# A change to a kernel

A Trainium2 kernel in Tile. Each change is traced through the code before it is run; then its result is given, and at the end why.

## The inputs

From the reference program:

~~~python
D_MODEL = 1024
BATCH = 1
SEQ = 256
DEPTH = 2
HEAD_DIM = 64
NORM_EPS = 1e-6
GMLP_GROUPS = 8
GMLP_WIDTH = GMLP_GROUPS * HEAD_DIM
GMLP_CHUNK = 128
FOX_HEADS = 8
FOX_WIDTH = FOX_HEADS * HEAD_DIM
FOX_Q_BLOCK = 128
MOBA_HEADS = 8
MOBA_WIDTH = MOBA_HEADS * HEAD_DIM
MOBA_BLOCK = 256
MOBA_TOPK = 3
MOBA_Q_CHUNK = 16
ROPE_THETA = 500000.0
ROPE_DIM = HEAD_DIM // 4
SSM_HEADS = 12
SSM_HEAD_DIM = 64
SSM_WIDTH = SSM_HEADS * SSM_HEAD_DIM
SSM_GROUPS = 2
SSM_STATE = 128
SSM_CONV = 4
SSM_CHUNK = 128
SSM_CONV_DIM = SSM_WIDTH + 2 * SSM_GROUPS * SSM_STATE
N_BRANCH = 4
D_FF = 4 * D_MODEL
IN_SPLITS = (2 * GMLP_WIDTH, 3 * FOX_WIDTH, FOX_HEADS, 3 * MOBA_WIDTH,
             SSM_WIDTH, SSM_CONV_DIM, SSM_HEADS, N_BRANCH * D_MODEL)
IN_COLS = sum(IN_SPLITS)
kernel_name = 'conditioned_hybrid_gmlp_fox_moba_ssd_trunk'
~~~

The reference program's inputs, by name, type and shape:

~~~text
x: float32 [1, 256, 1024]
c: float32 [1, 1024]
ada_w: float32 [2, 1024, 6144]
ada_b: float32 [2, 6144]
norm_mix_w: float32 [2, 1024]
w_in: float32 [2, 1024, 10260]
gmlp_ln_w: float32 [2, 512]
gmlp_ln_b: float32 [2, 512]
gmlp_ws: float32 [2, 8, 128, 128]
gmlp_bs: float32 [2, 8, 128]
fox_f_bias: float32 [2, 8]
ssm_conv_w: float32 [2, 4, 1280]
ssm_conv_b: float32 [2, 1280]
ssm_dt_bias: float32 [2, 12]
ssm_a_log: float32 [2, 12]
ssm_d: float32 [2, 12]
ssm_norm_w: float32 [2, 768]
w_branch_a: float32 [2, 512, 1024]
w_branch_b: float32 [2, 512, 1024]
w_branch_c: float32 [2, 512, 1024]
w_branch_d: float32 [2, 768, 1024]
w_out: float32 [2, 1024, 1024]
norm_mlp_w: float32 [2, 1024]
mlp_w1: float32 [2, 1024, 4096]
mlp_w2: float32 [2, 4096, 1024]
final_norm_w: float32 [1024]
~~~

## The kernel

This version passes the check below. Parts that the changes do not touch are left out, as marked.

~~~python
from contextlib import ExitStack
import concourse.bass as bass
import concourse.tile as tile
from concourse import mybir
from concourse._compat import with_exitstack
F32 = mybir.dt.float32
F32R = mybir.dt.float32r
BF16 = mybir.dt.bfloat16
AF = mybir.ActivationFunctionType
ALU = mybir.AluOpType
AX = mybir.AxisListType
PSUM = bass.MemoryType.PSUM
P = 128
D = 1024
L = 2
NT = 2
KT = 8
EPS = 1e-6
C_U, C_V = 0, 512
C_FQ, C_FK, C_FV, C_FF = 1024, 1536, 2048, 2560
C_MQ, C_MK, C_MV = 2568, 3080, 3592
C_Z, C_DT, C_G = 4104, 6152, 6164
NH = 8
SH = 12
LOOKAHEAD = 3
N_IDLE = 24
(R_SS1, R_NMIX, R_NMLP, R_CW, R_CB, R_SS2, R_SNW, R_LNW, R_LNB) = 0, 16, 24, 32, 72, 82, 98, 104, 108
N_ROWS = 112
K_ID, K_U, K_ROPE, K_SEL, K_MA, K_MB, K_IND, K_C = 0, 128, 256, 320, 340, 341, 342, 362
N_CST = 370
Q_COL, Q_B20, Q_DCOL = 0, N_ROWS, N_ROWS + 20
N_PAR = N_ROWS + 26
Q_W20, Q_ALOG, Q_BSB, Q_WS = 0, 256, 268, 780
N_BIG = 1804
BRANCHES = {"a": (0, 4), "d": (3, 6), "b": (1, 4), "c": (2, 4)}
def stream():
    units = []
    def plan_w(key, src, l, c0, kt0):
        units.append(("w", key, (src, l, kt0 * P, c0)))
    def plan_chunk(key, src, l, c0, nk):
        for k in range(0, nk, 2):
            plan_w(key, src, l, c0, k)
    def ada_list(l, pairs):
        return [("ada", (l, j, k), ("ada_w", l, k * P, j * D)) for pair in pairs for k in range(KT) for j in pair]
    pend = ada_list(0, ((2,), (3, 4), (5,))) + ada_list(1, ((0, 1), (2,), (3, 4), (5,)))
    for l in range(L):
# ... lines 47 to 61 left out
        def plan_branch(br):
            gi, nk = BRANCHES[br]
            for n in range(2):
                plan_chunk((l, f"g{br}{n}"), "w_in", l, C_G + gi * D + 512 * n, KT)
            for n in range(2):
                plan_chunk((l, f"p{br}{n}"), "w_branch_" + br, l, 512 * n, nk)
        for nm, c0 in (("fq", C_FQ), ("fk", C_FK), ("fv", C_FV)):
# ... lines 69 to 71 left out
        for nm, c0 in (("mq", C_MQ), ("mk", C_MK), ("mv", C_MV)):
# ... lines 73 to 79 left out
        for b in range(2, 9):
# ... lines 81 to 83 left out
            if b < 8:
                plan_chunk((l, f"w1{b}"), "mlp_w1", l, 512 * b, KT)
    def weight(key):
        l, nm = key
        if nm[0] == "w":
            return 0.0 if nm in ("w10", "w260", "w270", "w261", "w271") else 1.0
        if nm[0] == "z":
            return 0.0 if key == (0, "z0") else 0.4
        for c, r in (("m", 0.6), ("ga", 0.0), ("gd", 0.0), ("pd", 0.0),
                     ("pa", 0.25), ("gb", 0.45), ("pb", 0.45),
                     ("gc", 0.45), ("pc", 0.45), ("o0", 0.45), ("f", 0.0)):
            if nm.startswith(c):
                return r
        return 0.0
# ... lines 98 to 116 left out
def trunk_kernel(ctx: ExitStack, tc: tile.TileContext, a: dict, out: bass.AP):
    nc = tc.nc
    v, s, g, te = nc.vector, nc.scalar, nc.gpsimd, nc.tensor
    def pool(name, bufs, space=None):
        kw = {"space": space} if space is not None else {}
        return ctx.enter_context(tc.tile_pool(name=name, bufs=bufs, **kw))
    cp = pool("const", 1)
    rp = pool("ring", 6)
    ap_ = pool("act", 1)
    mp = pool("mix", 1)
    sp = pool("small", 2)
# ... lines 128 to 130 left out
    def w2(shape, nm, dt=F32, tag="w2"):
        return mp.tile(shape, dt, tag=tag, bufs=4 if tag == "w2" else 2, name=nm)
    def tok(nm):
        return mp.tile([P, 512], F32, tag="tok", bufs=7, name=nm)
    def gps(nm):
        return pg.tile([P, 512], F32, tag="gemm", name=nm)
    def xps(nm):
        return px.tile([P, 512], F32, tag="mx", name=nm)
    def tps(nm):
        return pt.tile([P, 4, P], F32, tag="tp", name=nm)
    early = ExitStack()
    early.enter_context(tc.manual_schedule())
    idle = mp.tile([P, 512], BF16, tag="w2", bufs=4, name="idle")
    v.memset(idle, 0.0)
    ps = tps("idle").rearrange("p a c -> p (a c)")
    for _ in range(N_IDLE):
        te.matmul(ps, idle[:, 0:P], idle, start=True, stop=True)
    cst = cp.tile([P, N_CST], F32, name="cst")
    s.dma_start(cst, a["cst"])
    ident = cst[:, K_ID:K_ID + P]
    upper = cst[:, K_U:K_U + P]
    rope = cst[:, K_ROPE:K_ROPE + 64].rearrange("p (t c f) -> p t c f", t=2, c=2)
# ... lines 153 to 155 left out
    identb = cp.tile([P, P], BF16, name="identb")
    v.tensor_copy(identb, ident)
    onesr = cp.tile([P, P], F32R, name="onesr")
    v.tensor_scalar(onesr, ident, 0.0, 1.0, op0=ALU.mult, op1=ALU.add)
    ones = onesr.bitcast(F32)
    onesa = cp.tile([80, P], F32R, name="onesa")
    v.tensor_scalar(onesa, ones[:80], mka, None, op0=ALU.mult)
    nhalf = cp.tile([P, 4], F32, name="nhalf")
    v.memset(nhalf, -0.5)
    x = []
    for t in range(NT):
        xt = cp.tile([P, D], F32, name=f"x{t}")
        nc.sync.dma_start(xt, a["x"][0, t * P:(t + 1) * P, :])
        x.append(xt)
    params, mods = {}, {}
    def load_par(l, q):
        par = ap_.tile([P, N_PAR], F32, tag="par", bufs=2, name=f"par{l}")
        q.dma_start(par, a["par"][l])
        params[l] = {"col": par[:, 0:N_ROWS], "b20": par[:, Q_B20:Q_B20 + 20],
                     "dcol": par[:, Q_DCOL:Q_DCOL + 6]}
    def load_big(l, q):
        narrow_ = ap_.tile([P, Q_BSB], F32, tag="w20", bufs=1, name=f"w20_{l}")
        q.dma_start(narrow_, a["big"][l, :, Q_W20:Q_BSB])
        w20 = narrow_[:, 0:Q_ALOG].rearrange("p (k c) -> p k c", k=KT)
        wst = ap_.tile([P, 8, P], F32, tag="wst", bufs=1, name=f"wst{l}")
        q.dma_start(wst.rearrange("p g c -> p (g c)"), a["big"][l, :, Q_WS:N_BIG])
        bsb = ap_.tile([P, 4, P], F32, tag="bsb", bufs=1, name=f"bsb{l}")
        q.dma_start(bsb.rearrange("p g c -> p (g c)"), a["big"][l, :, Q_BSB:Q_WS])
        g.affine_select(wst, wst, pattern=[[0, 8], [1, P]], compare_op=ALU.is_ge, fill=0.0, base=0,
                        channel_multiplier=-1)
        params[l].update(w20=w20, alog=narrow_[:, Q_ALOG:Q_BSB], bsb=bsb, wst=wst)
    def spatial_sum(l):
        col, bsb, wst = params[l]["col"], params[l]["bsb"], params[l]["wst"]
        ps = tps(f"wsum{l}")
        for f in range(4):
            for e in range(2):
                te.matmul(ps[e * 64:(e + 1) * 64, f, :], ones[:, 0:64], wst[:, 2 * f + e, :], start=True, stop=True)
        for f in range(4):
            v.scalar_tensor_tensor(bsb[:, f, :], ps[:, f, :], col[:, R_LNB + f:R_LNB + f + 1], bsb[:, f, :],
                                   op0=ALU.mult, op1=ALU.add)
        return
        yield
# ... lines 198 to 200 left out
    ready, acc, ada0 = {}, {}, {}
    def ada_step(l, j, k, raw):
        if k == 0:
            acc[l, j] = ap_.tile([P, D], F32, tag="acc", bufs=3, name=f"acc{l}{j}")
            v.tensor_scalar(acc[l, j], raw, csil[:, 0:1], None, op0=ALU.mult)
        else:
            v.scalar_tensor_tensor(acc[l, j], raw, csil[:, k:k + 1], acc[l, j], op0=ALU.mult, op1=ALU.add)
        if k == KT - 1 and j in (1, 2, 4, 5):
            start(ada_end(l, j))
    def ada_end(l, j):
# ... lines 211 to 228 left out
        ps = tps(f"ssp{l}{j}").rearrange("p a c -> p (a c)")
# ... lines 230 to 235 left out
        tp = tps(f"sst{l}{j}")
# ... lines 237 to 239 left out
        r0 = R_SS1 if j == 1 else R_SS2
        rn = R_NMIX if j == 1 else R_NMLP
        ab = ap_.tile([P, 16], F32, tag=f"ab{j}", bufs=2, name=f"ab{l}{j}")
# ... lines 243 to 259 left out
    def load_one():
        i = st["d"]
        st["d"] += 1
        kind, key, _ = units[i]
        src = a["wpk"][i]
        if kind == "ada0":
            f, j, k = key
            tag = where0[f % 2][2 * (1 - j) + k // 4]
            raw = (ap_ if tag == "acc" else mp).tile([P, 4, 256], F32, tag=tag, bufs={"acc": 3, "s6": 1}.get(tag, 2),
                                                     name=f"raw{i}")
            nc.sync.dma_start(raw.rearrange("p k c -> p (k c)"), src)
        else:
            raw = rp.tile([P, 1024], F32, tag="raw", bufs=5, name=f"raw{i}")
            nc.sync.dma_start(raw, src)
        ready[i] = raw
    def fetch_one(later=None):
        i = st["f"]
        kind, key, _ = units[i]
        st["f"] += 1
        while st["d"] <= i:
            load_one()
        raw = ready[i]
        if kind == "ada0":
            f, j, k = key
            if f > 1 and j == 1:
                if k == 0:
                    ada0[f, 1] = w2([P, 256], f"ac0{f}")
                for q in range(4):
                    if k + q == 0:
                        v.tensor_scalar(ada0[f, 1], raw[:, q, :], csil[:, 0:1], None, op0=ALU.mult)
                    else:
                        v.scalar_tensor_tensor(ada0[f, 1], raw[:, q, :], csil[:, k + q:k + q + 1], ada0[f, 1],
                                               op0=ALU.mult, op1=ALU.add)
                return
            if k == 0 and (f, 0) not in ada0:
                ada0[f, 0] = tps(f"sh0{f}").rearrange("p a c -> p (a c)") if f else xps("sh00")
            for q in range(4):
                te.matmul(ada0[f, 0][32 * q:32 * q + 32, 256 * j:256 * j + 256], csilb[:, k + q, :], raw[:, q, :],
                          start=k == 0, stop=k == 4)
            return
        if kind == "ada":
            ada_step(*key, raw)
            return
        where = lent.get(i)
        if where is None:
            hi = rp.tile([P, 1024], F32R, tag="hi", bufs=4, name=f"hi{i}")
            lo = rp.tile([P, 1024], F32R, tag="lo", bufs=4, name=f"lo{i}")
        elif where == "qk":
            hi, lo = [mp.tile([P, 1024], F32R, tag="qk", bufs=2, name=f"{w}{i}") for w in ("hi", "lo")]
        elif where in ("s6", "s10"):
            two = mp.tile([P, 2, 1024], F32R, tag=where, bufs=1, name=f"hl{i}")
            hi, lo = two[:, 0, :], two[:, 1, :]
        else:
            tags = ("rr", "rr", "pm", "pm") if where == "rr" else ("pT", "pT", "cb", "state")
            q = [mp.tile([P, 512], F32R, tag=g_, bufs=1 if g_ in ("cb", "state") else 2, name=f"hq{i}{n}")
                 for n, g_ in enumerate(tags)]
            for j in range(2):
                s.copy(q[j], raw[:, 512 * j:512 * j + 512])
                v.tensor_sub(q[2 + j], raw[:, 512 * j:512 * j + 512], q[j].bitcast(F32))
            ready[i] = (q[0:2], q[2:4])
            return
        s.copy(hi, raw)
        if later is None:
            v.tensor_sub(lo, raw, hi.bitcast(F32))
        else:
            later.append(lambda: v.tensor_sub(lo, raw, hi.bitcast(F32)))
        ready[i] = [[w[:, 512 * j:512 * j + 512] for j in range(2)] for w in (hi, lo)]
    def take(key, n):
        got = []
        while len(got) < n:
            i = st["c"]
            if units[i][0] == "w":
                assert units[i][1] == key, (units[i][1], key)
                got.append(i)
            st["c"] += 1
        return got
    def ahead(i, end=None):
        n = LOOKAHEAD
        end = len(units) if end is None else end
        while st["f"] < min(i + 1 + n, end):
            if st["f"] in group_of:
                n = LOOKAHEAD + 3
            fetch_one()
    running = []
    def start(gen, wait=0):
        running.append([gen, wait])
        if wait < 0:
            step(running[-1])
        return gen
    def step(item):
        try:
            item[1] = next(item[0])
        except StopIteration:
            running.remove(item)
    def pump():
        for item in list(running):
            item[1] -= 1
            if item[1] < 0 and item in running:
                step(item)
    def drain(gen=None):
        for item in list(running):
            if gen is None or item[0] is gen:
                while item in running:
                    step(item)
    def unit_mms(i, t, ps, xhi, xlo, kt0, first, last):
        hi, lo = ready[i]
        for j in range(2):
            k = kt0 + j
            te.matmul(ps, xhi[:, k, :], hi[j], start=first and j == 0, stop=False)
            te.matmul(ps, xhi[:, k, :], lo[j], start=False, stop=False)
            te.matmul(ps, xlo[:, k, :], hi[j], start=False, stop=last and j == 1)
    def gemm(key, nk, xs, ps=None, start=True, stop=True, alloc=gps):
        n = nk // 2
        if ps is None:
            ps = [alloc(f"ps_{key[0]}{key[1]}_{t}") for t in range(NT)]
        for u in range(n):
            i = take(key, 1)[0]
            ahead(i)
            for t in range(NT):
                unit_mms(i, t, ps[t], xs[t][0], xs[t][1], 2 * u, start and u == 0, stop and u == n - 1)
            pump()
        return ps
    def by_tile(parts):
        got = [take(p[0], p[1]) for p in parts]
        for t in range(NT):
            for (key, n, xs, bank, start_, stop_, after), ids in zip(parts, got):
                ps = bank(t)
                for u, i in enumerate(ids):
                    ahead(i, got[-1][-1] + 1 if t == 0 else None)
                    unit_mms(i, t, ps, xs[t][0], xs[t][1], 2 * u, start_ and u == 0, stop_ and u == n - 1)
                    pump()
                if after is not None:
                    after(t, ps)
    def rstd(src, scale, n, nm):
        r = sp.tile([P, n], F32, tag="rstd", bufs=4, name=nm)
        g.tensor_scalar(r, src, scale, EPS, op0=ALU.mult, op1=ALU.add)
        g.tensor_tensor(r, r, nhalf[:, 0:n], op=ALU.pow)
        return r
    def norm_sum(t, nm):
        xn = mp.tile([P, D], F32, tag="mg", bufs=2, name=f"xn{nm}{t}")
        ss = sp.tile([P, 4], F32, tag="ss", bufs=4, name=f"ss{nm}{t}")
        r = sp.tile([P, 1], F32, tag="rstd", bufs=4, name=f"r{nm}{t}")
        for n in range(2):
            s.activation(xn[:, n * 512:n * 512 + 512], x[t][:, n * 512:n * 512 + 512], AF.Square, scale=1.0 / 32,
                         accum_out=ss[:, n:n + 1])
            if n == 0:
                g.tensor_scalar(ss[:, 0:1], ss[:, 0:1], EPS, None, op0=ALU.add)
        g.tensor_tensor(r, ss[:, 0:1], ss[:, 1:2], op=ALU.add)
        g.tensor_tensor(r, r, nhalf[:, 0:1], op=ALU.pow)
        return xn, r
    def norm_T(t, ab, hi, lo, nm, full=None, wait=2):
        xn, r = norm_sum(t, nm)
        for n in range(2):
            v.tensor_scalar(xn[:, n * 512:n * 512 + 512], x[t][:, n * 512:n * 512 + 512], r, None, op0=ALU.mult)
        yield wait
        for q in range(2):
            ps = tps(f"nt{nm}{t}{q}")
# ... lines 417 to 422 left out
            for j in range(4):
                k = 4 * q + j
                if j % 2:
                    s.activation(f[:, j, :], ps[:, j, :], AF.Identity, scale=ab[:, 8 + k:9 + k], bias=ab[:, k:k + 1])
                else:
                    v.tensor_scalar(f[:, j, :], ps[:, j, :], ab[:, 8 + k:9 + k], ab[:, k:k + 1],
                                    op0=ALU.mult, op1=ALU.add)
            hilo(hi[:, 4 * q:4 * q + 4, :], lo[:, 4 * q:4 * q + 4, :], f)
    def xT_tiles(nm):
        r = []
        for t in range(NT):
            r.append((ap_.tile([P, KT, P], F32R, tag=f"xh{t}", name=f"xh{nm}{t}"),
                      ap_.tile([P, KT, P], F32R, tag=f"xl{t}", name=f"xl{nm}{t}")))
        return r
    def yT_tiles(nm, n, tag):
        return [[mp.tile([P, n, P], F32R, tag=tag, bufs=4, name=f"y{w}{nm}{t}") for w in "hl"] for t in range(NT)]
    def hilo(hi, lo, src):
        s.copy(hi, src)
        v.tensor_sub(lo, src, hi.bitcast(F32))
    def transposes(tk, nm, n=4):
        ps = tps(nm)
        for j in range(n):
            te.transpose(ps[:, j, :], tk[:, j * P:(j + 1) * P], ident)
        return ps
    def attention(nm, ys, qT, kT, vt, bias):
        groups = [(0, 0), (1, 0), (1, 1)]
        pn = {}
        def scores(t, b):
# ... lines 451 to 466 left out
            for e in range(2):
                nn = f"{nm}{t}{b}{e}"
                sc = scs[e]
                nmx = sp.tile([P, 4], F32, tag="nmax", bufs=4, name=f"nm{nn}")
                v.tensor_reduce(nmx[:, 0:hpb], sc, axis=AX.X, op=ALU.max, negate=True)
                p_ = w2([P, hpb, w], f"p{nn}", F32, "pm")
                sm = sp.tile([P, 4], F32, tag="sums", bufs=4, name=f"sm{nn}")
                for i in range(hpb):
                    s.activation(p_[:, i, :], sc[:, i, :], AF.Exp, bias=nmx[:, i:i + 1], accum_out=sm[:, i:i + 1])
                rc = sp.tile([P, 4], F32, tag="rec", bufs=4, name=f"rc{nn}")
# ... lines 477 to 480 left out
        def decays(t, b):
            nkb = t + 1
            hpb = 4 // nkb
            _, vb, ind = bias
            for e in range(2):
                h0 = 2 * hpb * b + e
                rf = w2([80, hpb, nkb * P], f"rf{nm}{t}{b}{e}", F32R, "rr")
                for i, h in enumerate(range(h0, h0 + 2 * hpb, 2)):
                    s.activation(rf[:, i, :], vb[:, 0:nkb * P].bitcast(F32), AF.Copy, scale=ind[:, h:h + 1])
                pn["rf", t, b, e] = rf
# ... lines 491 to 493 left out
        for gi, (t, b) in enumerate(groups):
# ... lines 495 to 521 left out
            yield 2
    def qk_post(l, nm, part, ps, tT, rot):
        tks = []
        for t in range(NT):
            tk = tok(f"{nm}{part}{l}{t}")
            s.activation(tk, ps[t], AF.Copy, scale=0.125 if part == "q" else 1.0)
            if rot:
                k4 = tk.rearrange("p (h c) -> p h c", h=NH)[:, :, 0:16].rearrange("p h (a f) -> p h a f", a=2)
                ra = w2([P, NH, 2, 8], f"ra{part}{l}{t}")
                rb = w2([P, NH, 2, 8], f"rb{part}{l}{t}")
                cs = rope[:, t, 0, None, :].to_broadcast([P, NH, 16]).rearrange("p h (a f) -> p h a f", a=2)
                sn = rope[:, t, 1, None, :].to_broadcast([P, NH, 16]).rearrange("p h (a f) -> p h a f", a=2)
                v.tensor_tensor(ra, k4, cs, op=ALU.mult)
                v.tensor_tensor(rb, k4[:, :, ::-1, :], sn, op=ALU.mult)
                v.tensor_tensor(k4, ra, rb, op=ALU.add)
            tks.append(tk)
        yield 1
        for t in range(NT):
            tp = transposes(tks[t], f"{nm}{part}t{l}{t}")
            if t == 0:
                v.tensor_copy(tT[:, :, t * P:(t + 1) * P], tp)
            else:
                s.copy(tT[:, :, t * P:(t + 1) * P], tp)
            yield 0
    def qkv(l, nm, hT, rot):
        tr = []
        for part in ("q", "k"):
            ps = gemm((l, nm + part), KT, hT)
            tT = mp.tile([P, 4, 2 * P], F32, tag="qk", bufs=2, name=f"{nm}{part}T{l}")
            start(qk_post(l, nm, part, ps, tT, rot), -1)
            tr.append(tT)
        ps = gemm((l, nm + "v"), KT, hT)
        vt = []
        for t in range(NT):
            vt.append(tok(f"{nm}v{l}{t}"))
            s.copy(vt[t], ps[t])
        return tr[0], tr[1], vt
    def gmlp(l, ps, ya):
# ... lines 560 to 567 left out
        for t in range(NT):
            tk = vn[t]
            bs = sp.tile([P, 6], F32, tag="bst", name=f"bst{l}{t}")
            v.bn_stats(bs, tk)
            mv = sp.tile([P, 2], F32, tag="bmv", name=f"bmv{l}{t}")
# ... lines 573 to 576 left out
        for t in range(NT):
# ... lines 578 to 590 left out
            yield 1
    def zx_post(l, n, ps, zs, xb):
        tks = []
        for t in range(NT):
            tk = tok(f"zx{l}{n}{t}")
            s.copy(tk, ps[t])
            tks.append(tk)
        yield 1
        for t in range(NT):
            tp = transposes(tks[t], f"zxT{l}{n}{t}")
            for lo_, hi_ in ((0, 2), (2, 4)):
                f0 = 4 * n + lo_
                if f0 < 6:
                    s.copy(zs[:, f0:f0 + 2, t * P:(t + 1) * P], tp[:, lo_:hi_, :])
                else:
                    s.copy(xb[:, f0 - 6:f0 - 4, 3 + t * P:3 + (t + 1) * P], tp[:, lo_:hi_, :])
            yield 0
    def narrow(l, full, res):
        pr = params[l]
        ps = xps(f"nar{l}")
        for k in range(KT):
            j = k % 4
            te.matmul(ps[32 * j:32 * j + 32, 0:256], pr["w20"][:, k, :], full[:, k, :], start=k < 4, stop=k >= 4)
        sm = w2([P, 256], f"narr{l}")
        v.tensor_copy(sm, ps[:, 0:256])
        yield 0
        p2 = xps(f"nar2{l}")[:, 0:40].rearrange("p (t c) -> p t c", t=2)
        for t in range(NT):
            te.matmul(p2[:, t, :], sm[:, t * P:(t + 1) * P], sel, start=True, stop=True)
        u = sp.tile([P, 2, 20], F32, tag="n0", bufs=1, name=f"n0{l}")
        v.tensor_tensor(u, p2, pr["b20"][:, None, :].to_broadcast([P, 2, 20]), op=ALU.add)
        n = sp.tile([P, 2, 20], F32, tag="n1", bufs=1, name=f"n1{l}")
        v.scalar_tensor_tensor(n, u, -1.0, u, op0=ALU.mult, op1=ALU.min)
        res["u"], res["n"] = u, n
    def mamba(l, zs, xb, ys, res, zx):
# ... lines 626 to 644 left out
        e = sp.tile([P, 2, 20], F32, tag="n2", bufs=1, name=f"n2{l}")
        ea = sp.tile([P, SH], F32, tag="ea", bufs=1, name=f"ea{l}")
        s.activation(e, n, AF.Exp)
        s.activation(ea, pr["alog"], AF.Exp)
        z = sp.tile([P, 2, 20], F32, tag="n3", bufs=1, name=f"n3{l}")
# ... lines 650 to 660 left out
        dt = ap_.tile([P, 2, SH], F32, tag="dt", bufs=1, name=f"dt{l}")
        v.scalar_tensor_tensor(dt, u[:, :, 8:20], 0.0, q[:, :, 8:20], op0=ALU.max, op1=ALU.add)
        cat = sp.tile([P, 2, 20], F32, tag="cat", bufs=1, name=f"cat{l}")
# ... lines 664 to 672 left out
        cum = sp.tile([P, 3, 20], F32, tag="cum", bufs=1, name=f"cum{l}")
        v.tensor_copy(cum, p3)
        dec = ap_.tile([P, SH], F32, tag="dec", bufs=1, name=f"dec{l}")
        v.tensor_sub(dec, cum[:, 2, 8:20], cum[:, 0, 8:20])
        s.activation(dec, dec, AF.Exp)
        c4 = sp.tile([P, 2, 4, 20], F32, tag="c4", bufs=1, name=f"c4{l}")
        ch = sp.tile([P, 2, 20], F32R, tag="ch", bufs=1, name=f"ch{l}")
# ... lines 680 to 684 left out
        bt = sp.tile([P, 256], F32, tag="bt", bufs=1, name=f"bt{l}")
        for t in range(NT):
            xd = mp.tile([P, SH, 64], F32, tag="xdt", bufs=2, name=f"xdt{l}{t}")
# ... lines 688 to 700 left out
        va = ap_.tile([80, 2 * P], F32R, tag="va", bufs=1, name=f"va{l}")
        vb = ap_.tile([80, 2 * P], F32R, tag="vb", bufs=1, name=f"vb{l}")
        ps = tps(f"cT{l}")
# ... lines 704 to 714 left out
        cb = mp.tile([P, 2, 2, P], F32, tag="cb", bufs=1, name=f"cbs{l}")
# ... lines 716 to 722 left out
        state = mp.tile([P, 768], F32, tag="state", bufs=1, name=f"state{l}")
# ... lines 724 to 728 left out
        sqg = [sp.tile([P, 256], F32, tag="sq", bufs=2, name=f"sqg{l}{gi}") for gi in range(2)]
        rrs, ms = {}, {}
        r = sp.tile([P, 2, 2], F32, tag="sr", bufs=1, name=f"sr{l}")
        def group_rstd(gi):
            ps = tps(f"sqp{l}{gi}")
            for t in range(NT):
                te.matmul(ps[:, 0, t:t + 1], sqg[gi][:, t * P:(t + 1) * P], ones[:, 0:1], start=True, stop=True)
            v.tensor_scalar(r[:, gi], ps[:, 0, 0:2], 1.0 / 384.0, EPS, op0=ALU.mult, op1=ALU.add)
            g.tensor_tensor(r[:, gi], r[:, gi], nhalf[:, 0:2], op=ALU.pow)
        def make_rr(f):
            rrs[f] = w2([80, 2, 2, P], f"rr{l}{f}", F32R, "rr")
            for e_ in range(2):
                s.activation(rrs[f][:, :, e_, :], va.bitcast(F32).rearrange("p (t c) -> p t c", t=2), AF.Copy,
                             scale=ind[:, 8 + 2 * f + e_:9 + 2 * f + e_])
# ... lines 743 to 805 left out
    def residual(ps, t, n, gr):
        tm = w2([P, 512], f"rs{gr.name}{t}{n}")
        xs_ = x[t][:, n * 512:n * 512 + 512]
        v.tensor_tensor(tm, gr[:, n * 512:n * 512 + 512], ps, op=ALU.mult)
        v.tensor_tensor(xs_, xs_, tm, op=ALU.add)
    def hidden_post(l, b, pw, hb):
        qs = {}
        for t in pw:
            qs[t] = w2([P, 512], f"rl{l}{b}{t}")
            s.activation(qs[t], pw[t], AF.Relu)
            s.activation(qs[t], qs[t], AF.Square)
        yield 1
        for t in pw:
            tp = transposes(qs[t], f"hd{l}{b}{t}")
            hilo(hb[t][0], hb[t][1], tp)
            yield 0
    load_par(0, s)
    fullp = mp.tile([P, KT, 2 * P], F32, tag="s10", bufs=1, name="full0")
    hT = xT_tiles("h0")
    ccol = cst[:, K_C:K_C + KT]
    nr = [norm_sum(0, "a0")]
    cth = sp.tile([P, KT], F32, tag="cth", bufs=1, name="cth")
    s.activation(cth, ccol, AF.Tanh, scale=0.5)
    csil = cp.tile([P, KT], F32, name="csil")
    v.scalar_tensor_tensor(csil, cth, 1.0, ccol, op0=ALU.add, op1=ALU.mult)
    v.tensor_scalar(csil, csil, 0.5, None, op0=ALU.mult)
    csilb = sp.tile([P, KT, 32], F32, tag="sq", bufs=2, name="csilb")
    v.tensor_copy(csilb, csil[:, :, None].to_broadcast([P, KT, 32]))
    nr.append(norm_sum(1, "a0"))
    for _ in range(12):
        load_one()
    for t in range(NT):
        xn, r = nr[t]
        for q in range(2):
            c = slice(512 * q, 512 * q + 512)
            v.tensor_scalar(xn[:, c], x[t][:, c], r, None, op0=ALU.mult)
    for t in range(NT):
        fetch_one()
        if t == 1:
            fetch_one()
        for q in range(2):
            xn = nr[t][0]
            c = slice(512 * q, 512 * q + 512)
            tp = transposes(xn[:, c], f"nt0{t}{q}")
            (v.tensor_copy if q else s.copy)(fullp[:, 4 * q:4 * q + 4, t * P:(t + 1) * P], tp)
    ab = ap_.tile([P, 16], F32, tag="ab1", bufs=2, name="ab01")
    def first_sums(f, sm):
        ps = tps(f"sc0{f}")
        for j, part, w in ((1, ada0[f, 1], ones) if f > 1 else (1, sm[:, 256:512], sel), (0, sm, sel)):
            for i in range(2):
                te.matmul(ps[:, 0, 2 * j + i:2 * j + i + 1], part[:, i * P:(i + 1) * P], w[:, 0:1],
                          start=True, stop=True)
        return ps
    def first_h(f, ps, later):
# ... lines 860 to 871 left out
        for t in range(NT):
            hilo(hT[t][0][:, 2 * f:2 * f + 2, :], hT[t][1][:, 2 * f:2 * f + 2, :],
                 fullp[:, 2 * f:2 * f + 2, t * P:(t + 1) * P])
    def put(dst, ps_pair):
        dst.append(ps_pair)
    next_h = None
    for l in range(L):
        pr = params[l]
        res = {}
        if l == 0:
            full = fullp
            firsts = {nm: [gps(f"ps_0{nm}_{t}") for t in range(NT)] for nm in "uv"}
            def first_mms(f, nm, ts=range(NT)):
                if ts[0] == 0:
                    got[nm] = take((0, nm), 1)[0]
                for t in ts:
                    unit_mms(got[nm], t, firsts[nm][t], hT[t][0], hT[t][1], 2 * f - 2, f == 1, f == 4)
            got = {}
            for f in range(5):
# ... lines 891 to 894 left out
                if f < 4:
                    while units[st["f"]][0] == "ada0":
                        fetch_one()
                    n = 512 if f < 2 else 256
                    sm = w2([P, n], f"sm0{f}")
                    s.copy(sm, ada0[f, 0][:, 0:n])
                if f > 0:
                    fetch_one()
                    first_mms(f, "v", [0])
                if f < 4:
                    ps = first_sums(f, sm)
                    later = []
                    fetch_one(later)
                if f > 0:
                    first_mms(f, "v", [1])
                if f < 4:
                    first_h(f, ps, later)
                    fetch_one()
                if f == 0:
                    fetch_one()
                    firsts["z0"] = [xps(f"ps_0z0_{t}") for t in range(NT)]
                if f > 0:
                    first_mms(f, "z0")
                if f == 3:
                    maskf = w2([P, 2, P], "maskf")
                    nc.sync.dma_start(maskf.rearrange("p m c -> p (m c)"), a["msk"])
                    load_big(0, nc.sync)
            early.close()
            ctx.enter_context(tc.manual_schedule(engines={mybir.EngineType.SP}))
            mask = cp.tile([P, 2, P], BF16, name="mask")
            v.tensor_copy(mask, maskf)
            maskq, maskl = mask[:, 0, :], mask[:, 1, None, :].to_broadcast([P, 4, P])
            pu, pv, pz = firsts["u"], firsts["v"], firsts["z0"]
            start(spatial_sum(0))
        else:
            hT, full = next_h
            pu, pv, pz = [], [], None
            by_tile([((l, nm), 4, hT, lambda t, nm=nm: gps(f"ps_{l}{nm}_{t}"), True, True,
                      lambda t, ps, lst=lst: lst.append(ps)) for nm, lst in (("u", pu), ("v", pv))])
        ya = yT_tiles(f"a{l}", 4, "y2")
        start(gmlp(l, (pu, pv), ya), -1)
        zs = mp.tile([P, 6, 2 * P], F32, tag="s6", bufs=1, name=f"zs{l}")
        xb = mp.tile([P, 10, 2 * P + 3], F32, tag="s10", bufs=1, name=f"xb{l}")
        yd = yT_tiles(f"d{l}", 6, "y3")
        zx = []
        if pz is not None:
            zx = [start(zx_post(l, 0, pz, zs, xb), -1)]
        start(narrow(l, full, res))
        for n in range(1 if l == 0 else 0, 4):
            ps = gemm((l, f"z{n}"), KT, hT)
            zx.append(start(zx_post(l, n, ps, zs, xb), -1))
        g.memset(xb[:, :, 0:3], 0.0)
        gen_d = mamba(l, zs, xb, yd, res, zx)
        start(gen_d, 4)
        qT, kT, vt = qkv(l, "f", hT, False)
        mg = [mp.tile([P, D], F32, tag="mg", bufs=2, name=f"mg{l}{t}") for t in range(NT)]
        def gates(br, n):
            pgt = gemm((l, f"g{br}{n}"), KT, hT)
            th = []
            for t in range(NT):
                h = tok(f"th{l}{br}{n}{t}")
                s.activation(h, pgt[t], AF.Tanh, scale=0.5)
                th.append(h)
            return th
        def add(br, n, t, th, pp):
            dst = mg[t][:, n * 512:n * 512 + 512]
            if br == "a":
                v.scalar_tensor_tensor(dst, th[t], 1.0, pp[t], op0=ALU.add, op1=ALU.mult)
            else:
                v.scalar_tensor_tensor(th[t], th[t], 1.0, pp[t], op0=ALU.add, op1=ALU.mult)
                v.tensor_tensor(dst, dst, th[t], op=ALU.add)
        def branch(br, ys, before=None, last=None):
            ths = [gates(br, n) for n in range(2)]
            if before is not None:
                before()
            if last is not None:
                def after(n):
                    def f(t, ps):
                        add(br, n, t, ths[n], {t: ps})
                        last(t, n)
                    return f
                by_tile([((l, f"p{br}{n}"), branches[br][1] // 2, ys, lambda t, n=n: gps(f"ps_{l}p{br}{n}_{t}"), True,
                          True, after(n)) for n in range(2)])
                return
            for n in range(2):
                pp = gemm((l, f"p{br}{n}"), branches[br][1], ys)
                for t in range(NT):
                    add(br, n, t, ths[n], pp)
# ... lines 983 to 985 left out
        yb = yT_tiles(f"b{l}", 4, "y2")
        gen_b, gen_c = [], []
        def before_d():
            drain(gen_d)
            gen_b.append(start(attention(f"f{l}", yb, qT, kT, vt, (res["va"], res["vb"], ind))))
        branch("d", yd, before=before_d)
        qTm, kTm, vtm = qkv(l, "m", hT, True)
        yc = yT_tiles(f"c{l}", 4, "y3")
        gen_c.append(start(attention(f"m{l}", yc, qTm, kTm, vtm, None), 2))
        branch("b", yb, before=lambda: drain(gen_b[0]))
        mT = xT_tiles(f"m{l}")
        def merge_T(t, q):
            tp = transposes(mg[t][:, q * 512:q * 512 + 512], f"mT{l}{t}{q}")
            s.activation(mT[t][0][:, 4 * q:4 * q + 4, :], tp, AF.Copy, scale=0.5)
            v.scalar_tensor_tensor(mT[t][1][:, 4 * q:4 * q + 4, :], tp, 0.5,
                                   mT[t][0][:, 4 * q:4 * q + 4, :].bitcast(F32), op0=ALU.mult, op1=ALU.subtract)
        def merge_gen(t, q):
            merge_T(t, q)
            return
            yield
        branch("c", yc, before=lambda: drain(gen_c[0]),
               last=lambda t, n: start(merge_gen(t, n), 0 if t == 0 else 1))
        h2 = xT_tiles(f"h2{l}")
        def after_o(n):
            def f(t, ps):
                residual(ps, t, n, mods[l, 2])
                if n == 1:
                    start(norm_T(t, mods[l, 4], h2[t][0], h2[t][1], f"b{l}"))
            return f
        by_tile([((l, f"o{n}"), 4, mT, lambda t, n=n: gps(f"ps_{l}o{n}_{t}"), True, True, after_o(n))
                 for n in range(2)])
        yps = [[gps(f"yps{l}{t}{n}") for n in range(2)] for t in range(NT)]
        hid = {}
        def hidden_tiles(b):
            hid[b] = [[mp.tile([P, 4, P], F32R, tag="y2" if b % 2 else "y3", bufs=4, name=f"h{w}{l}{b}{t}")
                       for w in "hl"] for t in range(NT)]
        gens = []
        def first_hidden(b):
            def f(t, ps):
                if t == 0:
                    hidden_tiles(b)
                gens.append(start(hidden_post(l, b, {t: ps}, hid[b]), -1))
            return f
        by_tile([((l, f"w1{b}"), 4, h2, lambda t, b=b: xps(f"ps_{l}w1{b}_{t}"), True, True, first_hidden(b))
                 for b in range(2)])
        for b in range(2, 9):
            for n in range(2) if b < 8 else ():
                p = b - 2
                gemm((l, f"w2{p}{n}"), 4, hid[p], ps=[yps[0][n], yps[1][n]], start=p == 0, stop=False)
            if b < 8:
                pw = gemm((l, f"w1{b}"), KT, h2, alloc=xps)
                hidden_tiles(b)
                gen_h = start(hidden_post(l, b, dict(enumerate(pw)), hid[b]), -1)
            if b == 2 and l + 1 < L:
                load_big(l + 1, nc.sync)
            if b == 4 and l + 1 < L:
                start(spatial_sum(l + 1))
        if l + 1 < L:
            nh = xT_tiles(f"h{l + 1}")
            nf = mp.tile([P, KT, 2 * P], F32, tag="s10", bufs=1, name=f"full{l + 1}")
            next_h = (nh, nf)
        if l + 1 == L:
            fw = ap_.tile([P, D], F32, tag="acc", bufs=3, name="fw")
            nc.sync.dma_start(fw, a["final_norm_w"])
            ends = {}
        def last_norm(t, n, ps):
            c = slice(n * 512, n * 512 + 512)
            if n == 0:
                ends[t] = (mp.tile([P, D], F32, tag="mg", bufs=2, name=f"xnz{t}"),
                           sp.tile([P, 4], F32, tag="ss", bufs=4, name=f"ssz{t}"),
                           sp.tile([P, 1], F32, tag="rstd", bufs=4, name=f"rz{t}"))
# ... lines 1057 to 1078 left out
        def after_w2(n):
            def f(t, ps):
                if l + 1 == L:
                    last_norm(t, n, ps)
                    return
                residual(ps, t, n, mods[l, 5])
                if n == 1:
                    start(norm_T(t, mods[l + 1, 1], nh[t][0], nh[t][1], f"a{l + 1}", nf))
            return f
# ... lines 1088 to 1108 left out
_INS = ['x', 'c', 'ada_w', 'ada_b', 'norm_mix_w', 'w_in', 'gmlp_ln_w', 'gmlp_ln_b', 'gmlp_ws', 'gmlp_bs',
# ... lines 1110 to 1112 left out
def _lay_out(w):
# ... lines 1114 to 1116 left out
    given = _constants()
# ... lines 1118 to 1120 left out
    wpk = np.empty((len(units), P, 1024), f)
    for i, (kind, _, (src, l, r0, c0)) in enumerate(units):
# ... lines 1123 to 1125 left out
    par = np.zeros((L, P, N_PAR), f)
    big = np.zeros((L, P, N_BIG), f)
    for l in range(L):
# ... lines 1129 to 1135 left out
        big[l, :, Q_ALOG:Q_BSB] = w["ssm_a_log"][l]
        par[l, :, Q_DCOL:Q_DCOL + 6] = np.repeat(w["ssm_d"][l].reshape(6, 2).T, 64, axis=0)
        w20 = big[l, :, Q_W20:Q_ALOG].reshape(P, KT, 32)
        wi = w["w_in"][l].reshape(KT, P, -1).transpose(1, 0, 2)
        w20[:, :, 0:8] = wi[:, :, C_FF:C_FF + 8]
        w20[:, :, 8:20] = wi[:, :, C_DT:C_DT + 12]
        big[l, :, Q_BSB:Q_WS] = np.repeat(w["gmlp_bs"][l].reshape(4, 2, P).transpose(1, 0, 2), 64, axis=0).reshape(P, 512)
        big[l, :, Q_WS:N_BIG] = w["gmlp_ws"][l].transpose(2, 0, 1).reshape(P, 1024)
    given.update(x=w["x"], ada_b=w["ada_b"], final_norm_w=np.repeat(w["final_norm_w"][None, :], P, axis=0), wpk=wpk, par=par, big=big)
    return {n: np.ascontiguousarray(v) for n, v in given.items()}
def kernel(**inputs):
    import concourse.bacc as _bacc
    import concourse.tile as _tile
    from concourse import mybir as _mybir
    from concourse.bass_utils import run_bass_kernel_spmd as _run
    nc = _bacc.Bacc("TRN2", target_bir_lowering=False, num_devices=1)
    arrays, aps = {}, {}
    for name, arr in _lay_out(inputs).items():
        arrays[f"in_{name}_dram"] = arr
        aps[name] = nc.dram_tensor(f"in_{name}_dram", arr.shape, _mybir.dt.from_np(arr.dtype),
                                   kind="ExternalInput").ap()
    out = nc.dram_tensor("out_0_dram", (1, NT * P, D), _mybir.dt.float32, kind="ExternalOutput").ap()
    with _tile.TileContext(nc) as tc:
        trunk_kernel(tc, aps, out)
    r = _run(nc, [arrays], core_ids=[0])
    return r.results[0]["out_0_dram"]
~~~

## The check

Each version is built for the chip and then run in the instruction-level simulator with its race detector on. The run must end, and the outputs must be finite and agree with the reference within bounds. A version can fail by a data race, a semaphore race, a deadlock, NaN or inf, wrong values, a read of memory that it has not written, or a refusal by the build. The simulator fills memory that was never written with NaN and refuses most reads of bytes that still belong to an earlier tile. Tile gives a tile its slot at its first write; tiles of one tag take their slots in the order in which the code first writes them, while other ready work may be reordered; a deadlock over slots is found when the kernel is built. The race detector takes semaphore waits and drains, with what follows from them, as order. Queue order serves between TensorE's matmuls and transposes, except in the row-tile case below; on another engine it does not order a compute instruction's write after an earlier compute instruction's read, whatever the distance. It also counts as data races, when nothing orders them, two engines on one PSUM bank and 32-partition quadrant, reads included; two matmuls from different row tiles of one tiling mode into one bank and quadrant; and two Pool instructions in which different Q7 cores both read or both write the same 16 partitions, the cores being counted from each operand's start partition. A wait on an engine's compute instruction covers its earlier compute instructions. Most reads of SBUF or PSUM bytes last written under another tensor's name are refused, padding included.

## Change 1, to the kernel above

~~~diff
--- before.py
+++ after.py
@@ -23,7 +23,6 @@
 NH = 8
 SH = 12
 LOOKAHEAD = 3
-N_IDLE = 24
 (R_SS1, R_NMIX, R_NMLP, R_CW, R_CB, R_SS2, R_SNW, R_LNW, R_LNB) = 0, 16, 24, 32, 72, 82, 98, 104, 108
 N_ROWS = 112
 K_ID, K_U, K_ROPE, K_SEL, K_MA, K_MB, K_IND, K_C = 0, 128, 256, 320, 340, 341, 342, 362
@@ -142,9 +141,14 @@
     early.enter_context(tc.manual_schedule())
     idle = mp.tile([P, 512], BF16, tag="w2", bufs=4, name="idle")
     v.memset(idle, 0.0)
-    ps = tps("idle").rearrange("p a c -> p (a c)")
-    for _ in range(N_IDLE):
-        te.matmul(ps, idle[:, 0:P], idle, start=True, stop=True)
+    idle_ps = xps("idle")
+    def keep_busy(n):
+        for _ in range(n):
+            te.matmul(idle_ps, idle[:, 0:P], idle, start=True, stop=True)
+    fullp = mp.tile([P, KT, 2 * P], F32, tag="s10", bufs=1, name="full0")
+    for h in range(2):
+        nc.sync.dma_start(fullp[:, 4 * h:4 * h + 4, :].rearrange("p k c -> p (k c)"), a["xT"][h])
+    keep_busy(11)
     cst = cp.tile([P, N_CST], F32, name="cst")
     s.dma_start(cst, a["cst"])
     ident = cst[:, K_ID:K_ID + P]
@@ -162,11 +166,7 @@
     v.tensor_scalar(onesa, ones[:80], mka, None, op0=ALU.mult)
     nhalf = cp.tile([P, 4], F32, name="nhalf")
     v.memset(nhalf, -0.5)
-    x = []
-    for t in range(NT):
-        xt = cp.tile([P, D], F32, name=f"x{t}")
-        nc.sync.dma_start(xt, a["x"][0, t * P:(t + 1) * P, :])
-        x.append(xt)
+    x = [cp.tile([P, D], F32, name=f"x{t}") for t in range(NT)]
     params, mods = {}, {}
     def load_par(l, q):
         par = ap_.tile([P, N_PAR], F32, tag="par", bufs=2, name=f"par{l}")
@@ -379,6 +379,22 @@
                 unit_mms(i, t, ps[t], xs[t][0], xs[t][1], 2 * u, start and u == 0, stop and u == n - 1)
             pump()
         return ps
+    def gemm_T(key, xs, alloc):
+        ps = [alloc(f"pT_{key[0]}{key[1]}_{q}").rearrange("p (f c) -> p f c", f=2) for q in range(2)]
+        for u in range(KT // 2):
+            i = take(key, 1)[0]
+            ahead(i)
+            hi, lo = ready[i]
+            for f in range(4):
+                o = ps[f // 2][:, f % 2, :]
+                for j in range(2):
+                    k = 2 * u + j
+                    c = slice(f * P, (f + 1) * P)
+                    te.matmul(o, hi[j][:, c], xs[0][:, k, :], start=k == 0 and f % 2 == 0, stop=False)
+                    te.matmul(o, hi[j][:, c], xs[1][:, k, :], start=False, stop=False)
+                    te.matmul(o, lo[j][:, c], xs[0][:, k, :], start=False, stop=k == KT - 1 and f % 2 == 1)
+            pump()
+        return ps
     def by_tile(parts):
         got = [take(p[0], p[1]) for p in parts]
         for t in range(NT):
@@ -428,14 +444,13 @@
                     v.tensor_scalar(f[:, j, :], ps[:, j, :], ab[:, 8 + k:9 + k], ab[:, k:k + 1],
                                     op0=ALU.mult, op1=ALU.add)
             hilo(hi[:, 4 * q:4 * q + 4, :], lo[:, 4 * q:4 * q + 4, :], f)
-    def xT_tiles(nm):
-        r = []
-        for t in range(NT):
-            r.append((ap_.tile([P, KT, P], F32R, tag=f"xh{t}", name=f"xh{nm}{t}"),
-                      ap_.tile([P, KT, P], F32R, tag=f"xl{t}", name=f"xl{nm}{t}")))
-        return r
+    xall = [cp.tile([P, KT, NT * P], F32R, name=f"x{w}T") for w in "hl"]
+    def by_pos(pair):
+        return [[w[:, :, t * P:(t + 1) * P] for w in pair] for t in range(NT)]
+    def xT_tiles():
+        return by_pos(xall)
     def yT_tiles(nm, n, tag):
-        return [[mp.tile([P, n, P], F32R, tag=tag, bufs=4, name=f"y{w}{nm}{t}") for w in "hl"] for t in range(NT)]
+        return by_pos([mp.tile([P, n, NT * P], F32R, tag=tag, bufs=2, name=f"y{w}{nm}") for w in "hl"])
     def hilo(hi, lo, src):
         s.copy(hi, src)
         v.tensor_sub(lo, src, hi.bitcast(F32))
@@ -543,12 +558,22 @@
             else:
                 s.copy(tT[:, :, t * P:(t + 1) * P], tp)
             yield 0
+    def turned_post(ps, dst, scale=1.0):
+        yield 0
+        for q in range(2):
+            s.activation(dst[q], ps[q], AF.Copy, scale=scale)
+            yield 0
     def qkv(l, nm, hT, rot):
         tr = []
         for part in ("q", "k"):
-            ps = gemm((l, nm + part), KT, hT)
-            tT = mp.tile([P, 4, 2 * P], F32, tag="qk", bufs=2, name=f"{nm}{part}T{l}")
-            start(qk_post(l, nm, part, ps, tT, rot), -1)
+            if rot:
+                ps = gemm((l, nm + part), KT, hT)
+                tT = mp.tile([P, 4, 2 * P], F32, tag="qk", bufs=2, name=f"{nm}{part}T{l}")
+                start(qk_post(l, nm, part, ps, tT, rot), -1)
+            else:
+                ps = gemm_T((l, nm + part), xall, gps)
+                tT = mp.tile([P, 4, 2 * P], F32, tag="qk", bufs=2, name=f"{nm}{part}T{l}")
+                start(turned_post(ps, [tT[:, 2 * q:2 * q + 2, :] for q in range(2)], 0.125 if part == "q" else 1.0), -1)
             tr.append(tT)
         ps = gemm((l, nm + "v"), KT, hT)
         vt = []
@@ -819,11 +844,17 @@
             tp = transposes(qs[t], f"hd{l}{b}{t}")
             hilo(hb[t][0], hb[t][1], tp)
             yield 0
+    def hidden_turned(l, b, ps, hb):
+        yield 0
+        for q in range(2):
+            rl = w2([P, 2, NT * P], f"rl{l}{b}{q}")
+            s.activation(rl, ps[q], AF.Relu)
+            s.activation(rl, rl, AF.Square)
+            hilo(hb[0][:, 2 * q:2 * q + 2, :], hb[1][:, 2 * q:2 * q + 2, :], rl)
+            yield 0
     load_par(0, s)
-    fullp = mp.tile([P, KT, 2 * P], F32, tag="s10", bufs=1, name="full0")
-    hT = xT_tiles("h0")
+    hT = xT_tiles()
     ccol = cst[:, K_C:K_C + KT]
-    nr = [norm_sum(0, "a0")]
     cth = sp.tile([P, KT], F32, tag="cth", bufs=1, name="cth")
     s.activation(cth, ccol, AF.Tanh, scale=0.5)
     csil = cp.tile([P, KT], F32, name="csil")
@@ -831,23 +862,33 @@
     v.tensor_scalar(csil, csil, 0.5, None, op0=ALU.mult)
     csilb = sp.tile([P, KT, 32], F32, tag="sq", bufs=2, name="csilb")
     v.tensor_copy(csilb, csil[:, :, None].to_broadcast([P, KT, 32]))
-    nr.append(norm_sum(1, "a0"))
+    ms = tps("ms0")
+    sqs = [mp.tile([P, 4, NT * P], F32, tag="mg", bufs=2, name=f"sq0{h}") for h in range(2)]
+    for h in range(2):
+        for i in range(2):
+            s.activation(sqs[h][:, 2 * i:2 * i + 2, :], fullp[:, 4 * h + 2 * i:4 * h + 2 * i + 2, :], AF.Square,
+                         scale=1.0 / 32)
     for _ in range(12):
         load_one()
-    for t in range(NT):
-        xn, r = nr[t]
-        for q in range(2):
-            c = slice(512 * q, 512 * q + 512)
-            v.tensor_scalar(xn[:, c], x[t][:, c], r, None, op0=ALU.mult)
-    for t in range(NT):
-        fetch_one()
-        if t == 1:
-            fetch_one()
-        for q in range(2):
-            xn = nr[t][0]
-            c = slice(512 * q, 512 * q + 512)
-            tp = transposes(xn[:, c], f"nt0{t}{q}")
-            (v.tensor_copy if q else s.copy)(fullp[:, 4 * q:4 * q + 4, t * P:(t + 1) * P], tp)
+    for k in range(KT):
+        for t in range(NT):
+            te.matmul(ms[:, 0, t:t + 1], sqs[k // 4][:, k % 4, t * P:(t + 1) * P], ones[:, 0:1],
+                      start=k == 0 and t == 0, stop=k == KT - 1 and t == 1)
+    fetch_one()
+    r0 = sp.tile([P, 2], F32, tag="rstd", bufs=4, name="r0")
+    v.tensor_scalar(r0, ms[:, 0, 0:2], 1.0, EPS, op0=ALU.mult, op1=ALU.add)
+    g.tensor_tensor(r0, r0, nhalf[:, 0:2], op=ALU.pow)
+    dg0 = w2([P, 2, P], "dg0")
+    v.tensor_tensor(dg0, ident[:, None, :].to_broadcast([P, 2, P]), r0[:, :, None].to_broadcast([P, 2, P]),
+                    op=ALU.mult)
+    fetch_one()
+    rbp = tps("rb0").rearrange("p a c -> p (a c)")[:, 0:NT * P]
+    te.matmul(rbp, ones, dg0.rearrange("p t c -> p (t c)"), start=True, stop=True)
+    rb0 = sp.tile([P, NT * P], F32, tag="sq", bufs=2, name="rb0s")
+    s.copy(rb0, rbp)
+    for f in range(4):
+        v.tensor_tensor(fullp[:, 2 * f:2 * f + 2, :], fullp[:, 2 * f:2 * f + 2, :],
+                        rb0[:, None, :].to_broadcast([P, 2, NT * P]), op=ALU.mult)
     ab = ap_.tile([P, 16], F32, tag="ab1", bufs=2, name="ab01")
     def first_sums(f, sm):
         ps = tps(f"sc0{f}")
@@ -898,11 +939,15 @@
                     n = 512 if f < 2 else 256
                     sm = w2([P, n], f"sm0{f}")
                     s.copy(sm, ada0[f, 0][:, 0:n])
+                if f == 0:
+                    keep_busy(4)
                 if f > 0:
                     fetch_one()
                     first_mms(f, "v", [0])
                 if f < 4:
                     ps = first_sums(f, sm)
+                    if f == 0:
+                        keep_busy(6)
                     later = []
                     fetch_one(later)
                 if f > 0:
@@ -921,6 +966,8 @@
                     load_big(0, nc.sync)
             early.close()
             ctx.enter_context(tc.manual_schedule(engines={mybir.EngineType.SP}))
+            for t in range(NT):
+                nc.sync.dma_start(x[t], a["x"][0, t * P:(t + 1) * P, :])
             mask = cp.tile([P, 2, P], BF16, name="mask")
             v.tensor_copy(mask, maskf)
             maskq, maskl = mask[:, 0, :], mask[:, 1, None, :].to_broadcast([P, 4, P])
@@ -941,8 +988,9 @@
             zx = [start(zx_post(l, 0, pz, zs, xb), -1)]
         start(narrow(l, full, res))
         for n in range(1 if l == 0 else 0, 4):
-            ps = gemm((l, f"z{n}"), KT, hT)
-            zx.append(start(zx_post(l, n, ps, zs, xb), -1))
+            ps = gemm_T((l, f"z{n}"), xall, gps)
+            zx.append(start(turned_post(ps, [zs[:, f:f + 2, :] if f < 6 else xb[:, f - 6:f - 4, 3:3 + NT * P]
+                                             for f in (4 * n, 4 * n + 2)]), -1))
         g.memset(xb[:, :, 0:3], 0.0)
         gen_d = mamba(l, zs, xb, yd, res, zx)
         start(gen_d, 4)
@@ -993,7 +1041,7 @@
         yc = yT_tiles(f"c{l}", 4, "y3")
         gen_c.append(start(attention(f"m{l}", yc, qTm, kTm, vtm, None), 2))
         branch("b", yb, before=lambda: drain(gen_b[0]))
-        mT = xT_tiles(f"m{l}")
+        mT = xT_tiles()
         def merge_T(t, q):
             tp = transposes(mg[t][:, q * 512:q * 512 + 512], f"mT{l}{t}{q}")
             s.activation(mT[t][0][:, 4 * q:4 * q + 4, :], tp, AF.Copy, scale=0.5)
@@ -1005,7 +1053,7 @@
             yield
         branch("c", yc, before=lambda: drain(gen_c[0]),
                last=lambda t, n: start(merge_gen(t, n), 0 if t == 0 else 1))
-        h2 = xT_tiles(f"h2{l}")
+        h2 = xT_tiles()
         def after_o(n):
             def f(t, ps):
                 residual(ps, t, n, mods[l, 2])
@@ -1015,10 +1063,11 @@
         by_tile([((l, f"o{n}"), 4, mT, lambda t, n=n: gps(f"ps_{l}o{n}_{t}"), True, True, after_o(n))
                  for n in range(2)])
         yps = [[gps(f"yps{l}{t}{n}") for n in range(2)] for t in range(NT)]
-        hid = {}
+        hid, whole = {}, {}
         def hidden_tiles(b):
-            hid[b] = [[mp.tile([P, 4, P], F32R, tag="y2" if b % 2 else "y3", bufs=4, name=f"h{w}{l}{b}{t}")
-                       for w in "hl"] for t in range(NT)]
+            whole[b] = [mp.tile([P, 4, NT * P], F32R, tag="y2" if b % 2 else "y3", bufs=2, name=f"h{w}{l}{b}")
+                        for w in "hl"]
+            hid[b] = by_pos(whole[b])
         gens = []
         def first_hidden(b):
             def f(t, ps):
@@ -1033,15 +1082,15 @@
                 p = b - 2
                 gemm((l, f"w2{p}{n}"), 4, hid[p], ps=[yps[0][n], yps[1][n]], start=p == 0, stop=False)
             if b < 8:
-                pw = gemm((l, f"w1{b}"), KT, h2, alloc=xps)
+                pw = gemm_T((l, f"w1{b}"), xall, xps)
                 hidden_tiles(b)
-                gen_h = start(hidden_post(l, b, dict(enumerate(pw)), hid[b]), -1)
+                start(hidden_turned(l, b, pw, whole[b]), -1)
             if b == 2 and l + 1 < L:
                 load_big(l + 1, nc.sync)
             if b == 4 and l + 1 < L:
                 start(spatial_sum(l + 1))
         if l + 1 < L:
-            nh = xT_tiles(f"h{l + 1}")
+            nh = xT_tiles()
             nf = mp.tile([P, KT, 2 * P], F32, tag="s10", bufs=1, name=f"full{l + 1}")
             next_h = (nh, nf)
         if l + 1 == L:
@@ -1141,7 +1190,7 @@
         w20[:, :, 8:20] = wi[:, :, C_DT:C_DT + 12]
         big[l, :, Q_BSB:Q_WS] = np.repeat(w["gmlp_bs"][l].reshape(4, 2, P).transpose(1, 0, 2), 64, axis=0).reshape(P, 512)
         big[l, :, Q_WS:N_BIG] = w["gmlp_ws"][l].transpose(2, 0, 1).reshape(P, 1024)
-    given.update(x=w["x"], ada_b=w["ada_b"], final_norm_w=np.repeat(w["final_norm_w"][None, :], P, axis=0), wpk=wpk, par=par, big=big)
+    given.update(x=w["x"], xT=w["x"][0].reshape(NT * P, 2, 4, P).transpose(1, 3, 2, 0).reshape(2, P, 4 * NT * P), ada_b=w["ada_b"], final_norm_w=np.repeat(w["final_norm_w"][None, :], P, axis=0), wpk=wpk, par=par, big=big)
     return {n: np.ascontiguousarray(v) for n, v in given.items()}
 def kernel(**inputs):
     import concourse.bacc as _bacc
~~~

### Trace

1. The hunks, in order.
 - N_IDLE goes.
 - The idle matmuls move from a "tp" bank to an "mx" bank, `idle_ps`, behind `keep_busy`. `fullp` (tag "s10") is now loaded from `a["xT"]`.
 - The `x` tiles are created without their DMA.
 - `gemm_T` is new: turned products in two banks.
 - `xall` is two const tiles that replace xh0/xh1/xl0/xl1. The "y2"/"y3" pairs become two whole tiles with bufs=2.
 - `turned_post` serves `qkv` without rotation and the z chunks.
 - `hidden_turned` is new.
 - The first norm now runs on the transposed x through `sqs` (tag "mg"), `ms`, `r0`, `dg0`, `rbp` and `rb0` (tag "sq").
 - `keep_busy(4)` and `keep_busy(6)` enter f == 0, and the x DMAs follow `early.close()`.
 - z chunks, mT, h2, hid and nh are rewired, the `gen_h` assignment goes, and `_lay_out` adds xT.

2. Layout of xT. `reshape(256, 2, 4, 128).transpose(1, 3, 2, 0)` gives (2, 128, 4, 256). Element [h, p, k, tok] is x[tok, 512h + 128k + p]. `fullp[:, 4 * h:4 * h + 4, :]` takes 1024 floats per partition, so feature 128(4h+k)+p lands at block 4h+k. The removed transposes produced the same layout. Both halves, blocks 0–3 and 4–7, are written before the Square calls read them.

3. The norm. `scale=1.0 / 32` squared is 1/1024, and the 8 blocks × 128 partitions sum to the mean square. For k=0, t=0 the start flag clears the bank's bits. For k=0, t=1 there is no start: does it add to stale data? The bit of column 1 is clear, so it overwrites; the Trainium skill's PSUM page gives this as the idiom for two groups on disjoint columns with `first_mm` on the first only. At k=3 and k=7 both columns accumulate. `r0` then holds (mean+EPS)^-0.5 by token partition. `dg0[p,t,c]` is ident times r0[p,t], and the ones product gives r0[c,t] on all 128 partitions, in t-major columns 0..255, which matches `rb0` over `NT * P`. The in-place multiply yields x·r transposed, as before.

4. Operands of that section. VectorE reads `ms` from PSUM as its only tensor; Pool touches only SBUF `r0` and `nhalf`; ScalarE moves `rbp` out. In every new VectorE op the SBUF inputs start at partition 0. `ones` and `nhalf` are written earlier. All are legal.

5. Slots in the early section. "mx": idle_ps, then sh00, then z0_0 and z0_1 first written at f=1. Could z0_0 need the idle bank while idle matmuls still come? The last `keep_busy(6)` is in f=0, before any z0 matmul, so on TensorE it lies ahead. "tp": ms0, rb0, sc00; ms0 is read into r0 before sc00. "w2" has four slots: idle, dg0 and sm00 come before the last idle matmul, so none forces idle out first. "sq" has two: csilb and rb0. "mg" has two: sqs, both written before the twelve `load_one` calls; their readers need only fullp's DMA, issued first on the SP queue.

6. Fetch count. Before, three fetches preceded the loop; now two do. Is an ada0 unit lost? `while units[st["f"]][0] == "ada0": fetch_one()` in f=0 takes whatever remains before `s.copy(sm, ...)`. Nothing is lost.

7. `gemm_T` by hand. Each bank is [P, 2, 256] F32, 2 KiB. At u=0, f=0, j=0: start, columns 0–255. f=1, j=0: no start, columns 256–511, bits clear, so an overwrite; f=2 starts the second bank. At u=3, k=7, f=1 and f=3 carry stop; blocks 0 and 2 never do. The PSUM page states that `last_mm` has no observable effect. Products are hi·xhi, hi·xlo and lo·xhi, the same three terms. The stationary slice is [128,128] and the moving one [128,256]; both F32R, and each weight pair is written by `fetch_one`, lent forms included, since `hi[j][:, c]` slices a 512-column item.

8. Destinations. Feature block f goes to ps[f//2][:, f%2]. For q/k, `tT[:, 2 * q:2 * q + 2, :]` matches the old block order, with scale 0.125 kept for q. For z: n=1 gives zs 4:6 and xb 0:2; n=3 gives xb 6:8 and 8:10. Columns 3..258 are filled, and `g.memset` fills 0..2.

9. Emission timing. `start(..., -1)` runs to the first `yield 0`; pump 1 copies q=0, pump 2 copies q=1. The following gemm has 4 pumps, so a "gemm" bank pair is evacuated before the second following gemm wants it. For k, the fv gemm supplies them, ahead of the attention.

10. `xall` shared by h, mT, h2 and nh. Does a late writer overwrite live data? `merge_T` starts in branch c's p products, after the last hT reader (gates c). `norm_T` for t=0 starts after o1 at t=0 and writes tokens 0–127; remaining o products read 128–255. nh is written after the w17 `gemm_T`. In layer 1, u and v go by tile and z0 reads both halves afterwards. All sit in program order on one tile name, so Tile's tracking orders them.

11. Whole hidden tiles. "y3": hid[0] is read by w20 in b=2, then hid[2] is written; "y2" alternates likewise. yc, yb and yd are consumed by their branches before the next pair. Bytes: 6 KiB × 2 equals the old 3 KiB × 4; xall's 16 KiB equals the old four 4 KiB tiles. For b=7, two pumps finish hid[7]. The old form needed the same two for its t=0 part and a third for t=1. The order of the final products is not printed, but if w26 leads, its two units supply both pumps.

12. "mx" banks in the MLP: the w1{b} pair is evacuated within the four pumps of the two w2 gemms that precede w1{b+1}. No cycle appears.

13. `x[t]` is first written by the DMA after `early.close()`. The printed readers are `residual` and `norm_sum`, both later, and the old early readers are removed. `gen_h` has no printed reader; the closing lines are left out, so nothing can rest on them.

14. Weighing. No fault follows from the printed lines. The riskiest new access is the unstarted first matmul into a half bank in `gemm_T`, closed by `start=k == 0 and f % 2 == 0`, which always runs first in that bank. The remaining doubt lies in the omitted users of the reshaped tiles. The forecast is a pass.

Verdict before the run: it passes the check (chance of passing: 84 in 100).

### Result

The version passed the check. It also gave the right result on a Trainium2 chip.

## Why change 1 passed

A near version deadlocked:

~~~text
DeadlockException: Deadlock detected!
Tile xb0_581 (needed by I-1092, InstMemset from kernel.py::994) is waiting for a slot of tag 's10' of pool 'mix' (bufs=1); all of that tag's slots are held by full0_84.
Tile sq00_146 (needed by I-148, InstActivation from kernel.py::871) is waiting for a slot of tag 'mg' of pool 'mix' (bufs=2); all of that tag's slots are held by raw7_135, raw8_137.
Tile raw13_245 (needed by I-246, InstDMACopy from kernel.py::270) is waiting for a slot of tag 'acc' of pool 'act' (bufs=3); all of that tag's slots are held by raw0_121, raw1_123, raw2_125.
If the tiles on a line above must be live at the same time, raise bufs= for their tag or give some of them another tag.
[cut]
~~~

From that version to this one:

~~~diff
--- before.py
+++ after.py
@@ -863,6 +863,4 @@
     csilb = sp.tile([P, KT, 32], F32, tag="sq", bufs=2, name="csilb")
     v.tensor_copy(csilb, csil[:, :, None].to_broadcast([P, KT, 32]))
-    for _ in range(12):
-        load_one()
     ms = tps("ms0")
     sqs = [mp.tile([P, 4, NT * P], F32, tag="mg", bufs=2, name=f"sq0{h}") for h in range(2)]
@@ -871,4 +869,6 @@
             s.activation(sqs[h][:, 2 * i:2 * i + 2, :], fullp[:, 4 * h + 2 * i:4 * h + 2 * i + 2, :], AF.Square,
                          scale=1.0 / 32)
+    for _ in range(12):
+        load_one()
     for k in range(KT):
         for t in range(NT):
~~~

The tightest place is tag "mg" (`bufs=2`), shared by the two `sqs` tiles and prefetched ada0 raws. Each tile takes its slot at its first write, in code order (the stated Tile rule; the message agrees).

Here the Square activations come before `for _ in range(12): load_one()`, so `sqs` get both slots. They read `fullp`, whose DMAs come first in the sync code. The `ms` matmuls read `sqs` against `ones`, which comes from `cst`. None of this needs a raw, so both slots come free and the raws' DMAs follow.

The near version differs only in running the twelve loads first. Its message shows `sq00_146` waiting on "mg", held by `raw7_135`, `raw8_137`. A raw is freed by its readers in `fetch_one`, written after the `ms` matmuls. `early.enter_context(tc.manual_schedule())` is in force, so those readers likely stay behind the `ms` matmuls, which wait for `sqs`: a cycle.

The waits of `raw13_245` on "acc" and `xb0_581` on "s10" are likely consequences. The exact pairing of raws to tags is in `where0`, which is left out.

The kernel before the change was protected likewise: `norm_sum` wrote both "mg" tiles before the loads. The chip run confirms this version's result. The near version gave no program.

The trace in hindsight. The forecast was right. Step 5 decided it, since it sets the `sqs` writes before the twelve loads, though it never traces what the reverse order does.

Step 5, "their readers need only fullp's DMA": the `ms` matmuls also read `ones[:, 0:1]`, built from `cst`, loaded on the scalar queue.

Step 13, "The printed readers are `residual` and `norm_sum`": `norm_T` also reads `x[t]` in its `v.tensor_scalar`, so there are three.

Steps 11 and 13 leaned on left-out lines for the final w2 products and for `gen_h`. The result settles those doubts for this build, as it does the slot counts of "tp" and "mx", whose pool lines are not printed.

To carry over. When a startup block writes tiles whose tag prefetched loads also borrow, check under a manual schedule that those tiles are first written before the loads, and that their release needs none of the loads' later readers.
